# A change to a kernel

A Trainium2 kernel in Tile for eight cores. Each change is traced through the code before it is run; then its result is given, and at the end why.

## The inputs

From the reference program:

~~~python
D_MODEL = 1024
BATCH = 1
SEQ = 512
DEPTH = 1
N_META = 16
GRID_W = 64
Q_BLOCK = 128
EPS = 1e-6
A_HEADS = 8
A_HEAD_DIM = 64
A_QK_WIDTH = A_HEADS * 2 * A_HEAD_DIM
A_V_WIDTH = A_HEADS * 2 * A_HEAD_DIM
B_HEADS = 8
B_KV_HEADS = 2
B_GROUP = B_HEADS // B_KV_HEADS
B_HEAD_DIM = 128
B_Q_WIDTH = B_HEADS * B_HEAD_DIM
B_KV_WIDTH = B_KV_HEADS * B_HEAD_DIM
ROPE_THETA = 10000.0
SPLITS = (A_QK_WIDTH, A_QK_WIDTH, A_V_WIDTH, B_Q_WIDTH, B_KV_WIDTH, B_KV_WIDTH, D_MODEL, D_MODEL)
IN_WIDTH = sum(SPLITS)
N_EXPERTS = 16
EXPERT_FF = 512
CAPACITY_FACTOR = 2
kernel_name = 'hybrid_diffattn_axialgqa_ecmoe_encoder'
_drawn_inputs = setup_float32
def setup_float32(seed: int = 0) -> dict:
    key = jax.random.key(0)
    ks = jax.random.split(key, 24)
    f32 = jnp.float32
    def nrm(k, shape, scale):
        return jax.random.normal(k, shape, f32) * scale
    def gain(k, shape):
        return 1.0 + 0.02 * jax.random.normal(k, shape, f32)
    return {
        'x': nrm(ks[0], (BATCH, SEQ, D_MODEL), 1.0),
        'meta_tokens': nrm(ks[1], (N_META, D_MODEL), 1.0),
        'g_mix': gain(ks[2], (DEPTH, D_MODEL)),
        'w_in': nrm(ks[3], (DEPTH, D_MODEL, IN_WIDTH), D_MODEL ** -0.5),
        'lambda_q1': nrm(ks[4], (DEPTH, A_HEAD_DIM), 0.1),
        'lambda_k1': nrm(ks[5], (DEPTH, A_HEAD_DIM), 0.1),
        'lambda_q2': nrm(ks[6], (DEPTH, A_HEAD_DIM), 0.1),
        'lambda_k2': nrm(ks[7], (DEPTH, A_HEAD_DIM), 0.1),
        'g_subln': gain(ks[8], (DEPTH, 2 * A_HEAD_DIM)),
        'g_qnorm': gain(ks[9], (DEPTH, B_HEAD_DIM)),
        'g_knorm': gain(ks[10], (DEPTH, B_HEAD_DIM)),
        'w_branch_a': nrm(ks[11], (DEPTH, A_V_WIDTH, D_MODEL), A_V_WIDTH ** -0.5),
        'w_branch_b': nrm(ks[12], (DEPTH, B_Q_WIDTH, D_MODEL), B_Q_WIDTH ** -0.5),
        'w_out': nrm(ks[13], (DEPTH, D_MODEL, D_MODEL), D_MODEL ** -0.5),
        'g_ffn': gain(ks[14], (DEPTH, D_MODEL)),
        'w_router': nrm(ks[15], (DEPTH, D_MODEL, N_EXPERTS), D_MODEL ** -0.5),
        'w_gate': nrm(ks[16], (DEPTH, N_EXPERTS, D_MODEL, EXPERT_FF), D_MODEL ** -0.5),
        'w_up': nrm(ks[17], (DEPTH, N_EXPERTS, D_MODEL, EXPERT_FF), D_MODEL ** -0.5),
        'w_down': nrm(ks[18], (DEPTH, N_EXPERTS, EXPERT_FF, D_MODEL), EXPERT_FF ** -0.5),
        'g_final': gain(ks[19], (D_MODEL,)),
    }
def setup_float32(seed=0):
    import zlib
    import numpy as np
    out = dict(_drawn_inputs(seed))
    spreads = {}
    factors = {'g_mix': 3.076,
     'lambda_k1': 3.209,
     'lambda_q2': 3.39,
     'g_subln': 4.672,
     'g_qnorm': 8.0,
     'g_knorm': 8.0,
     'g_ffn': 4.249,
     'g_final': 2.842}
    for name, (base, spread) in spreads.items():
        noise = np.random.default_rng([zlib.crc32(name.encode()), seed]).standard_normal(out[name].shape)
        drawn = base * np.exp(spread * noise) if base else spread * noise
        out[name] = __import__('jax').numpy.asarray(drawn.astype(out[name].dtype))
    for name, factor in factors.items():
        out[name] = (out[name] * factor).astype(out[name].dtype)
    return out
def setup_inputs():
    return {k: jnp.asarray(v).astype(jnp.bfloat16) for k, v in setup_float32(0).items()}
~~~

## The kernel

This version passes the check below. Parts that the changes do not touch are left out, as marked.

~~~python
from contextlib import ExitStack
import ml_dtypes
import numpy as np
from concourse import bass, mybir
F32, F16, BF = mybir.dt.float32, mybir.dt.float16, mybir.dt.bfloat16
ACT = mybir.ActivationFunctionType
ALU = mybir.AluOpType
AX = mybir.AxisListType
GROUPS = [list(range(8))]
EPS = 1e-6
NM = 16
RS = [(i * 128, 128) for i in range(4)] + [(512, 16)]
RP = [slice(0, 128)] * 4 + [slice(96, 112)]
RC = [slice(i * 128, i * 128 + 128) for i in range(4)] + [slice(416, 544)]
def input_shard_spec():
    ax = ("core_a", "core_b", "hbm")
    return {
        "w_gate": (None, ax, None, None),
        "w_up": (None, ax, None, None),
        "w_down": (None, ax, None, None),
    }
def _tables():
    eye = np.zeros((128, 256), np.float32)
    eye[np.arange(128), 64 + np.arange(128)] = 1.0
    iota = np.tile(np.arange(66, dtype=np.float32), (128, 1))
# ... lines 26 to 31 left out
    C = np.stack([cos, cos], 2).reshape(528, 128)
    S = np.stack([-sin, sin], 2).reshape(528, 128)
    def lay(a):
        o = np.zeros((128, 5, 128), np.float32)
        for i, (s, n) in enumerate(RS):
            b = 96 if i == 4 else 0
            o[b:b + n, i] = a[s:s + n]
        return o.reshape(128, 640)
    shared = np.concatenate([eye, iota, np.tile(np.eye(64, dtype=np.float32), (2, 2)), lay(C), lay(S)], 1).astype(np.float32)
# ... lines 41 to 64 left out
def kernel(tc, ins, outs):
# ... lines 66 to 68 left out
    t_shared = nc.inline_tensor(shared_np, name="tab_shared")
    t_own = nc.inline_tensor(own_np, name="tab_own")
# ... lines 71 to 75 left out
    pid = nc.sync.partition_id()
    SY, DV, SC, GP, PE = nc.sync, nc.vector, nc.scalar, nc.gpsimd, nc.tensor
    def act(o, i, f, **k):
        return SC.activation(o, i, f, **k)
    def halves(s, n):
        r = []
        for h in range(2):
            a, b = max(s, 264 * h), min(s + n, 264 * h + 264)
            if a < b:
                r.append((h, a - 264 * h, a - s, b - a))
        return r
    with tc.sbuf_pool(name="c", bufs=1) as cp, tc.sbuf_pool(name="w", bufs=2) as wp, ExitStack() as pstack:
        def T(shape, dt, name, tag=None):
            return cp.tile(shape, dt, name=name, tag=tag or name)
        SAME = {"junk3": "junk", "junk5": "zs", "eth": "rt1", "et": "rt2", "br0": "um", "br1": "zs"}
        def W(shape, dt, tag, bufs=2):
            t = SAME.get(tag, tag)
            return wp.tile(shape, dt, name=tag, tag=t, bufs=1 if t in ("junk", "um", "zs") else bufs)
        ps = {}
        def banks(name, single, pairs):
            pstack.close()
            ps["pool"], ps["n"] = pstack.enter_context(tc.psum_pool(name=name, bufs=8)), (single, pairs)
        def P(shape, dt=F32, c=False):
            if c:
                return ps["c"].tile(shape, dt, name="bankc", tag="bankc", bufs=2)
            return ps["pool"].tile(shape, dt, name="bank", tag="bank", bufs=ps["n"][0])
        def P2():
            return ps["pool"].tile([128, 2, 512], F32, name="pair", tag="pair", bufs=ps["n"][1])
        banks("ps1", 2, 2)
        ps["c"] = pstack.enter_context(tc.psum_pool(name="psc", bufs=2))
        mrb = T([128, 528], F16, "mrb")
        DV.memset(mrb[:], 0.0)
        scr = T([1, 32], BF, "scr")
        act(scr[:, 0:1], mrb[0:1, 0:1], ACT.Exp)
        ibf = T([128, 128], BF, "ibf")
        SY.dma_start(out=ibf[:], in_=t_eye[:, :])
        gv = T([17, 128], BF, "gv")
        SY.dma_start(out=gv[0:8, :], in_=ins["g_mix"][0, :].rearrange("(k p) -> k p", p=128))
        xv = ins["x"][0].rearrange("(i p) d -> p i d", p=128)
        wv = ins["w_in"][0].rearrange("(k p) f -> p k f", p=128)
        xt = [T([128, 4, 256], BF, f"x{j}") for j in range(4)]
        xm = T([128, 1024], BF, "x4")
        MR = RP[4]
        w1 = T([128, 8, 1024], BF, "w1", "m0")
        for j in range(4):
            SC.dma_start(out=xt[j][:], in_=xv[:, :, j * 256:(j + 1) * 256])
            if j == 0:
                SC.dma_start(out=xm[MR, :], in_=ins["meta_tokens"][:, :])
            for k in (2 * j, 2 * j + 1):
                SY.dma_start(out=w1[:, k, 0:512].rearrange("p (g f) -> p g f", g=4),
                             in_=wv[:, k, 0:4096].rearrange("p (g f) -> p g f", g=4)[:, :, bass.ds(pid * 128, 128)])
        xmy = T([66, 1024], BF, "xmy")
        SY.dma_start(out=xmy[0:64, :], in_=ins["x"][0, bass.ds(pid * 64, 64), :])
        SY.dma_start(out=xmy[64:66, :], in_=ins["meta_tokens"][bass.ds(pid * 2, 2), :])
        tab = T([128, 450], F32, "tab")
        SY.dma_start(out=tab[:], in_=t_shared[:, 0:450])
        gqk = T([128, 2, 128], BF, "gqk")
        SY.dma_start(out=gqk[:, 0, :], in_=ins["g_qnorm"][0, :].partition_broadcast(128))
        SY.dma_start(out=gqk[:, 1, :], in_=ins["g_knorm"][0, :].partition_broadcast(128))
        ropeo = T([66, 256], F32, "ropeo")
        SY.dma_start(out=ropeo[:], in_=t_own[bass.ds(pid, 1), :, :].rearrange("a p f -> (a p) f"))
        wkv = T([128, 8, 512], BF, "wkv", "wd")
        SY.dma_start(out=wkv[:], in_=wv[:, :, 4096:4608])
        qe = [T([128, 544], F16, f"qe{m}") for m in range(2)]
        ke = [T([128, 528], F16, f"ke{m}") for m in range(2)]
        for m in range(2):
            eb = 64 - 64 * m
            SY.dma_start(out=qe[m][eb:eb + 64, 0:528], in_=t_qx[bass.ds(pid, 1), :, :].rearrange("a p f -> (a p) f"))
            SY.dma_start(out=ke[m][eb:eb + 64, :], in_=t_kx[:, :])
        dg = T([128, 128], F16, "dg")
        SY.dma_start(out=dg[:], in_=t_diag[:, :])
        per = T([128, 2], F32, "per")
        SY.dma_start(out=per[:], in_=t_per[bass.ds(pid, 1), :, :].rearrange("a p f -> (a p) f"))
        lamv = T([128, 4, 64], BF, "lamv")
        for j, n in enumerate(["lambda_q1", "lambda_k1", "lambda_q2", "lambda_k2"]):
            SY.dma_start(out=lamv[:, j, :], in_=ins[n][0, :].partition_broadcast(128))
        rope = T([128, 1280], F32, "rope")
        SY.dma_start(out=rope[:], in_=t_shared[:, 450:1730])
        for g in range(2):
            SY.dma_start(out=w1[:, :, 512 + g * 128:640 + g * 128], in_=wv[:, :, bass.ds(pid * 128 + 4608 + g * 1024, 128)])
        SY.dma_start(out=gv[8:16, :], in_=ins["g_ffn"][0, :].rearrange("(k p) -> k p", p=128))
        SY.dma_start(out=gv[16:17, :], in_=ins["g_subln"][:, :])
        wr = T([128, 8, 16], BF, "wr")
        SY.dma_start(out=wr[:], in_=ins["w_router"][0].rearrange("(k p) e -> p k e", p=128))
        gff = T([128, 512], BF, "gff")
        for hf in range(2):
            SY.dma_start(out=gff[64 * hf:64 * hf + 64, :], in_=ins["g_ffn"][0, 512 * hf:512 * hf + 512].partition_broadcast(64))
        npiece = [0]
        last = []
        def piece(dst, src):
            if len(last) == 2:
                t = last.pop(0)
                i = npiece[0] % 30
                SY.dma_start(out=scr[0:1, i:i + 1], in_=t)
                npiece[0] += 1
            SY.dma_start(out=dst, in_=src)
            d = dst
            while len(d.shape) > 2:
                d = d[:, 0]
            last.append(d[0:1, 0:1])
# ... lines 176 to 178 left out
        for t, n in ((wa, "w_branch_a"), (wb, "w_branch_b"), (wo, "w_out")):
            for hh in range(4):
                piece(t[:, 2 * hh:2 * hh + 2, :], ins[n][0, 256 * hh:256 * hh + 256, :].rearrange("(k p) f -> p k f", p=128))
        ident = tab[:, 64:192]
        shifted = tab[:, 0:128]
        iota = tab[:, 256:322]
        both = tab[:, 322:450]
        ropeC = rope[:, 0:640].rearrange("p (i f) -> p i f", i=5)
        ropeS = rope[:, 640:1280].rearrange("p (i f) -> p i f", i=5)
        for m in range(2):
            GP.memset(qe[m][:, 528:544], 0.0)
        warm = P([128, 512])
        for _ in range(6):
            PE.matmul(warm[:], mrb[:, 0:128], mrb[:, 0:512], start=True, stop=True)
        i16 = T([128, 128], F16, "i16")
        GP.tensor_copy(i16[:], ibf[:])
        cm = T([64, 16], F16, "cm")
        GP.tensor_tensor(cm[:], i16[0:64, 0:16], i16[0:64, 32:48], ALU.add)
        ones = T([128, 1], F32, "ones")
        GP.memset(ones[:], 1.0)
        nhalf = T([128, 16], F32, "nhalf")
        GP.memset(nhalf[:], -0.5)
        gps = P([128, 8], BF)
        PE.transpose(gps[:], gv[0:8, :], ibf[0:8, 0:8])
        gmix = T([128, 8], F32, "gmix")
        DV.tensor_copy(gmix[:], gps[:])
        def rsqrt(o, ssum, n, np_, cols):
            t = W([128, 16], F32, "rs_t", 4)
            DV.tensor_scalar(t[0:np_, 0:cols], ssum, 1.0 / n, EPS, ALU.mult, ALU.add)
            GP.tensor_tensor(o, t[0:np_, 0:cols], nhalf[0:np_, 0:cols], ALU.pow)
        def a2a(*prs):
            dsts = [d for d, _ in prs]
            with tc.collective(replica_groups=GROUPS, shared_outs=dsts, sems=1) as cc:
                for d, s in prs:
                    cc.remote_dma_broadcast_einops(d, s, remote_sem=cc.sems[0], rearrange="R p S f -> S p R f")
                cc.wait_inc(cc.sems[0], 16 * len(prs), acquire=dsts)
        def gather(dst, src):
            with tc.collective(replica_groups=GROUPS, shared_outs=[dst], sems=1) as cc:
                cc.remote_dma_broadcast_einops(dst, src, remote_sem=cc.sems[0], repeat="R p f -> S p R f")
                cc.wait_inc(cc.sems[0], 16, acquire=[dst])
        uu = T([128, 2, 8, 544], F16, "uu", "m1")
        GP.memset(uu[:, 0, :, 528:544], 0.0)
        uhi, ulo = uu[:, 0], uu[:, 1]
        def usplit(ps, hi, lo, n):
            um = W([128, 8, 66], F32, "um", 1)
            DV.tensor_tensor(um[:, :, 0:n], ps, gmix[:].unsqueeze(2).broadcast_to([128, 8, n]), ALU.mult)
            DV.tensor_copy(hi, um[:, :, 0:n])
            DV.tensor_tensor(lo, um[:, :, 0:n], hi, ALU.subtract)
        psm = P([128, 8, 16], BF)
        for k in range(8):
            PE.transpose(psm[:, k, :], xm[MR, k * 128:(k + 1) * 128], ibf[MR, MR])
        usplit(psm[:], uhi[:, :, 512:528], ulo[:, :, 512:528], 16)
        zf = [P2(), P2()]
        zv = P([128, 512], c=True)
        ssp = T([128, 5, 4], F32, "ssp")
        def xT(k):
            xp = P([128, 512], BF)
            for i in range(4):
                PE.transpose(xp[:, i * 128:(i + 1) * 128], xt[k // 2][:, i, (k % 2) * 128:(k % 2) * 128 + 128], ibf[:])
            act(uhi[:, k, 0:512], xp[:], ACT.Copy, scale=gmix[:, k:k + 1])
            DV.scalar_tensor_tensor(ulo[:, k, 0:512], xp[:], gmix[:, k:k + 1], uhi[:, k, 0:512], ALU.mult, ALU.subtract)
        def squares(j):
            for i in range(4):
                if i % 2:
                    jk = W([128, 256], BF, "junk2")
                    act(jk[:], xt[j][:, i, :], ACT.Square, accum_out=ssp[:, i, j:j + 1])
                else:
                    jk = W([128, 256], BF, "junk4")
                    DV.scalar_tensor_tensor(jk[:], xt[j][:, i, :], 1.0, xt[j][:, i, :], ALU.mult, ALU.mult, accum_out=ssp[:, i, j:j + 1])
        GP.memset(ssp[:, 4, :], 0.0)
        ssx = T([128, 6], F32, "ssx")
        GP.memset(ssx[:, 5:6], 1.0)
        rx = T([128, 6], F32, "rx")
        r2 = T([128, 6], F32, "r2")
        rbc = T([128, 528], F32, "rbc")
        uo = T([128, 2, 8, 66], F16, "uo")
        def norms():
            junk = W([128, 1024], BF, "junk")
            act(junk[MR, :], xm[MR, :], ACT.Square, accum_out=ssp[MR, 4, 0:1])
            junk = W([128, 1024], BF, "junk")
            act(junk[0:66, :], xmy[:], ACT.Square, accum_out=ssx[0:66, 5:6])
            DV.reduce_sum(ssx[:, 0:5], ssp[:], AX.X)
            rsqrt(rx[:], ssx[:], 1024, 128, 6)
            DV.scalar_tensor_tensor(r2[:], rx[:], 1.0 / 128, rx[:], ALU.mult, ALU.mult)
        def rows_u():
            pso = P([128, 8, 66], BF)
            for k in range(8):
                PE.transpose(pso[:, k, :], xmy[:, k * 128:(k + 1) * 128], ibf[0:66, 0:66])
            usplit(pso[:], uo[:, 0], uo[:, 1], 66)
        def rbroadcast():
            rp = P([128, 512])
            rpm = P([128, 16])
            rb = T([128, 2, 5], BF, "rb")
            DV.tensor_copy(rb[:, 0, :], rx[:, 0:5])
            DV.tensor_tensor(rb[:, 1, :], rx[:, 0:5], rb[:, 0, :], ALU.subtract)
            for i, (s, n) in enumerate(RS):
                o = rp[:, s:s + n] if i < 4 else rpm[:]
                for x in range(2):
                    PE.matmul(o, rb[RP[i], x, i:i + 1].broadcast_to([n, 128]), ibf[RP[i], RP[i]], start=(x == 0), stop=(x == 1))
            act(rbc[:, 0:512], rp[:], ACT.Copy)
            act(rbc[:, 512:528], rpm[:], ACT.Copy)
        xT(0)
        for _ in range(6):
            PE.matmul(warm[:], mrb[:, 0:128], mrb[:, 0:512], start=True, stop=True)
        for k in range(8):
            if k < 7:
                xT(k + 1)
            if 1 <= k < 5:
                squares(k - 1)
            if k == 4:
                rows_u()
                norms()
            if k == 6:
                rbroadcast()
            def meta():
                PE.matmul(zf[0][:, 1, 264:392], uhi[:, k, RC[4]], w1[:, k, 256:384], start=False, stop=False)
            if k:
                meta()
            for j in range(2):
                for h in range(2):
                    PE.matmul(zf[j][:, h, 0:264], w1[:, k, j * 128:(j + 1) * 128], uhi[:, k, h * 264:(h + 1) * 264], start=(k == 0), stop=(k == 7))
            if not k:
                meta()
            for i in range(4):
                PE.matmul(zv[:, i * 128:(i + 1) * 128], uhi[:, k, i * 128:(i + 1) * 128], w1[:, k, 256:384], start=(k == 0 and i == 0), stop=(k == 7 and i == 3))
        rb2 = rbc[:].rearrange("p (a f) -> p a f", a=2)
        def two(t):
            return t.rearrange("p (a f) -> p a f", a=2)
        zq = T([128, 5, 128], F32, "zq", "band")
        GP.memset(zq[:, 4, :], 0.0)
        va = T([128, 5, 2, 128], F16, "va")
        GP.memset(va[:, 4], 0.0)
        def z_out(j, m):
            h = slice(64 * m, 64 * m + 64)
            DV.tensor_tensor(two((qe, ke)[j][m][h, 0:528]), zf[j][h, :, 0:264], rb2[h], ALU.mult)
        def v_out():
            act(va[MR, 4, 0, 0:128], zf[0][MR, 1, 264:392], ACT.Copy, scale=rx[MR, 4:5])
            for i in range(4):
                act(va[:, i, 0, 0:128], zv[:, i * 128:i * 128 + 128], ACT.Copy, scale=rx[:, i:i + 1])
        qz = {}
        def qb_mm(k):
            if not k:
                qz[0] = P([128, 512], c=True)
            for i in range(4):
                o = qz[0][:, i * 128:(i + 1) * 128]
                PE.matmul(o, uhi[:, k, i * 128:(i + 1) * 128], w1[:, k, 384:512], start=(k == 0 and i == 0), stop=False)
                PE.matmul(o, ulo[:, k, i * 128:(i + 1) * 128], w1[:, k, 384:512], start=False, stop=(k == 7 and i == 3))
        def qb_meta():
            qz[1] = P([128, 128])
            for k in range(8):
                PE.matmul(qz[1][:], uhi[:, k, RC[4]], w1[:, k, 384:512], start=(k == 0), stop=(k == 7))
        def q_out():
            for i in range(4):
                act(zq[:, i, :], qz[0][:, i * 128:(i + 1) * 128], ACT.Copy, scale=rx[:, i:i + 1])
            act(zq[MR, 4, :], qz[1][MR, :], ACT.Copy, scale=rx[MR, 4:5])
        ls = T([128, 2], F32, "ls")
        le = T([128, 2], F32, "le")
        nlam = T([128, 1], F32, "nlam")
        def lam():
            for x in range(2):
                jk = W([128, 256], BF, "junk4")
                DV.scalar_tensor_tensor(jk[:, 0:64], lamv[:, 2 * x, :], 1.0, lamv[:, 2 * x + 1, :], ALU.mult, ALU.mult, accum_out=ls[:, x:x + 1])
            act(le[:], ls[:], ACT.Exp)
            DV.tensor_tensor(nlam[:], le[:, 1:2], le[:, 0:1], ALU.subtract)
            DV.tensor_scalar(nlam[:], nlam[:], -0.2, None, ALU.add)
            GP.tensor_copy(nsel[32:64, :], nlam[32:64, :])
        def ropetab(oC, oS, iC, iS, g, n, cnt):
            GP.tensor_tensor(oC, iC, g.unsqueeze(1).broadcast_to([n, cnt, 128]), ALU.mult)
            v = "p i (b h f) -> p i b h f"
            for h in range(2):
                so = oS.rearrange(v, b=2, h=2)[:, :, :, h, :]
                si = iS.rearrange(v, b=2, h=2)[:, :, :, h, :]
                sg = g.rearrange("p (b h f) -> p b h f", b=2, h=2)[:, :, 1 - h, :]
                for b in range(2):
                    GP.tensor_tensor(so[:, :, b, :], si[:, :, b, :], sg[:, b, :].unsqueeze(1).broadcast_to([n, cnt, 32]), ALU.mult)
# ... lines 354 to 359 left out
        def sl(i):
            return slice(RS[i][0], RS[i][0] + RS[i][1])
        qk_hi = T([128, 5, 128], F16, "qk_hi")
        qk_lo = T([128, 5, 128], F16, "qk_lo")
        def scores(sr, i, pairs, diag):
            n = RS[i][1]
            dh = [p[0] for p in halves(*RS[i])] if diag and i < 4 else []
            for x, (a, b) in enumerate(pairs):
                fin = x == len(pairs) - 1
                for h in range(2):
                    PE.matmul(sr[0:n, h, 0:264], a[:, sl(i)], b[:, 264 * h:264 * h + 264], start=(x == 0), stop=fin and h not in dh)
            if diag and i < 4:
                for h, c, o, l in halves(*RS[i]):
                    PE.matmul(sr[:, h, c:c + l], i16[:], dg[:, o:o + l], start=False, stop=True)
        def send_T(src, name, gain=None):
            snd = T([128, 8, 66], F16, name + "_s")
            pst = P([128, 8, 66], F16)
            for i, (s, n) in enumerate(RS):
                o = pst[:, 2 * i:2 * i + 2, 0:64] if i < 4 else pst[:, :, 64:66]
                PE.transpose(o, src[0:n, i, :], i16[0:n, 0:n])
            act(snd[:], pst[:], ACT.Copy, scale=gain)
            rcv = T([128, 8, 66], F16, name + "_r")
            a2a((rcv[:], snd[:]))
            return rcv
        ET = mybir.EngineType
        ctl = ExitStack()
        ctl.enter_context(tc.manual_schedule(engines={ET.PE, ET.Activation, ET.DVE}))
        zk = P([128, 512])
        def zk_mm(k, x):
            if x:
                PE.matmul(zk[0:66, 0:256], uo[:, 1, k, :], wkv[:, k, 0:256], start=False, stop=(k == 7))
            else:
                PE.matmul(zk[0:66, :], uo[:, 0, k, :], wkv[:, k, :], start=(k == 0), stop=False)
        gsend = T([128, 8, 2, 66], F16, "gsend")
        gz = {}
        def gate_mm(j, h):
            gz[j, h] = P([128, 264])
            for k in range(8):
                PE.matmul(gz[j, h][:], w1[:, k, 512 + j * 128:640 + j * 128], uhi[:, k, h * 264:(h + 1) * 264], start=(k == 0), stop=(k == 7))
        zs = {}
        def gate_ev(j, h):
            if not h:
                zs[j] = T([128, 528], F32, f"zs{j}", ("gsend2", "uall")[j])
            act(zs[j][:, h * 264:h * 264 + 264], gz[j, h][:], ACT.Copy)
            if h:
                GP.tensor_tensor(zs[j][:], zs[j][:], rbc[:], ALU.mult)
        def gate_out(j):
            z = zs[j]
            act(z[:], z[:], ACT.Tanh, scale=0.5)
            GP.tensor_scalar(gsend[:, :, j, 0:64], z[:, 0:512].rearrange("p (s f) -> p s f", s=8), 0.5, 0.5, ALU.mult, ALU.add)
            GP.tensor_scalar(gsend[:, :, j, 64:66], z[:, 512:528].rearrange("p (s f) -> p s f", s=8), 0.5, 0.5, ALU.mult, ALU.add)
# ... lines 411 to 424 left out
        class Stage:
            def __init__(self, i, rows, m, scale):
                self.i, self.r, self.m, self.scale = i, rows, m, scale
                self.sr, self.nb, self.p, self.l, self.d = {}, {}, {}, {}, {}
            def mx(self, x=0):
                r = self.r
                mx = W([128, 1], F32, "mx", 4)
                DV.reduce_max(mx[r, :], self.sr[x][r, :, 0:264], AX.XY)
                self.nb[x] = W([128, 1], F32, "nbx", 4)
                if self.scale is None:
                    DV.tensor_scalar(self.nb[x][r, :], mx[r, :], rq[r, self.i:self.i + 1], -1.0, ALU.mult, ALU.mult)
                else:
                    DV.tensor_scalar(self.nb[x][r, :], mx[r, :], -self.scale, None, ALU.mult)
            def ex(self, x=0):
                r = self.r
                p = self.p[x] = ptiles[turn["p"] % 6]
                turn["p"] += 1
                l = self.l[x] = W([128, 1], F32, "l", 6)
                sc = rq[r, self.i:self.i + 1] if self.scale is None else self.scale
                act(two(p[r, 0:528]), self.sr[x][r, :, 0:264], ACT.Exp, scale=sc, bias=self.nb[x][r, :], accum_out=l[r, :])
            def rc(self):
                r, m = self.r, self.m
                for x in self.l:
                    base, f = self.norm(x)
                    rl = W([128, 1], F32, "rl", 4)
                    DV.reciprocal(rl[r, :], self.l[x][r, :])
                    d = self.d[x] = W([128, 128], F16, "dl", 4)
                    if f is None:
                        DV.tensor_scalar(d[r, 0:m], base, rl[r, :], None, ALU.mult)
                    else:
                        DV.tensor_scalar(d[r, 0:m], base, rl[r, :], f, ALU.mult, ALU.mult)
            def pre(self, w):
                self.pt = P([128, 4, 128])
                for _ in range(w):
                    PE.matmul(self.pt[:].rearrange("p j f -> p (j f)"), i16[:], mrb[:, 0:512], start=True, stop=True)
            def tr(self, late=False):
                r, m = self.r, self.m
                self.o = P2()[:, 0, 0:256].rearrange("p (a f) -> p a f", a=2) if late else P([128, 2, 128], c=True)
                for j in (4, 0, 1, 2, 3):
                    t = self.pt[:, j, 0:m] if j < 4 else self.o[:, 1, 0:m]
                    for x in self.p:
                        PE.matmul(t, self.p[x][r, RC[j]], self.d[x][r, 0:m], start=(x == 0), stop=(x == len(self.p) - 1))
            def te(self):
                m = self.m
                self.w = wtiles[turn["w"] % 3]
                turn["w"] += 1
                DV.tensor_copy(self.w[MR, 4, 0:m], self.o[MR, 1, 0:m])
                act(self.w[:, 0:4, 0:m], self.pt[:, :, 0:m], ACT.Copy)
        class StageA(Stage):
            def __init__(self, i):
                super().__init__(i, slice(0, 128 if i < 4 else 64), RS[i][1], 0.125)
            def sc(self, x=0):
                sr = self.sr[x] = P2()
                if self.i < 4:
                    scores(sr, self.i, [(qe[x], ke[x])], True)
                else:
                    for m in range(2):
                        for h in range(2):
                            PE.matmul(sr[32 * m:32 * m + 32, h, 0:264], qe[m][:, 512:544], ke[m][:, 264 * h:264 * h + 264], start=True, stop=True)
            def norm(self, x):
                return (i16[:], nlam[:] if x else None) if self.i < 4 else (cm[:], nsel[:])
            def av(self):
                n = self.m
                for j, (_, nj) in enumerate(RS):
                    PE.matmul(self.o[0:n, 0, :], self.w[:, j, 0:n], va[:, j, 0, :], start=(j == 0), stop=(j == 4))
            def oe(self):
                n, i = self.m, self.i
                DV.tensor_copy(t0[0:n, i, :], self.o[0:n, 0, :])
                jk = W([128, 256], BF, "junk2")
                act(jk[0:n, 0:128], t0[0:n, i, :], ACT.Square, accum_out=ssa[0:n, i:i + 1])
        class StageB(Stage):
            def __init__(self, i):
                super().__init__(i, RP[i], RS[i][1], None)
            def sc(self, x=0):
                sr = self.sr[0] = P2()
                for x, (a, b) in enumerate(((qkT["hi"], khi), (qkT["lo"], khi), (qkT["hi"], klo))):
                    for h in range(2):
                        PE.matmul(sr[:, h, 0:264], a[:, RC[self.i]], b[:, 264 * h:264 * h + 264], start=(x == 0), stop=(x == 2))
            def norm(self, x):
                return i16[self.r, self.r], None
            def av(self):
                for j, (_, nj) in enumerate(RS):
                    PE.matmul(self.o[:, 0, 0:self.m], va[:, j, 1, :], self.w[:, j, 0:self.m], start=(j == 0), stop=(j == 4))
            def oe(self):
                i = self.i
                o = self.o[:, 0, 0:self.m]
                if i < 4:
                    DV.tensor_copy(obs[:, 2 * i:2 * i + 2, 0:64], o.rearrange("p (s f) -> p s f", s=2))
                else:
                    DV.tensor_copy(obs[:, :, 64:66], o.rearrange("p (s f) -> p s f", s=8))
        kvs = T([66, 2, 3, 128], F16, "kvs")
        kz = {}
        def k_sq():
            z = zk[0:66, 0:256]
            ss = T([128, 2], F32, "ssk")
            jk = W([128, 256], BF, "junk2")
            for j in range(2):
                act(jk[0:66, 0:128], z[:, j * 128:(j + 1) * 128], ACT.Square, accum_out=ss[0:66, j:j + 1])
            act(kvs[:, :, 2, :], zk[0:66, 256:512].rearrange("p (a f) -> p a f", a=2), ACT.Copy, scale=rx[0:66, 5:6])
            kz["ss"] = ss
        def k_norm():
            ss = kz["ss"]
            t = T([128, 2], F32, "rs_k")
            DV.tensor_scalar(t[0:66, :], ss[0:66, :], r2[0:66, 5:6], EPS, ALU.mult, ALU.add)
            kz["rq"] = T([128, 2], F32, "rqk")
            GP.tensor_tensor(kz["rq"][0:66, :], t[0:66, :], nhalf[0:66, 0:2], ALU.pow)
        def k_rope():
            z = zk[0:66, 0:256]
            t1 = kz["t1"] = W([128, 2, 128], F32, "rt1")
            t2 = W([128, 2, 128], F32, "rt2")
            DV.tensor_tensor(t1[0:66], z.rearrange("p (j f) -> p j f", j=2), goC[:, 0, :].unsqueeze(1).broadcast_to([66, 2, 128]), ALU.mult)
            v = "p j (b h f) -> p j b h f"
            for h in range(2):
                tv = goS[:, 0, :].rearrange("p (b h f) -> p b h f", b=2, h=2)[:, :, h, :].unsqueeze(1).broadcast_to([66, 2, 2, 32])
                zv = z.rearrange("p (j b h f) -> p j b h f", j=2, b=2, h=2)[:, :, :, 1 - h, :]
                DV.tensor_tensor(t2[0:66].rearrange(v, b=2, h=2)[:, :, :, h, :], zv, tv, ALU.mult)
            kz["t2"] = t2
        def k_add():
            t1, t2 = kz["t1"], kz["t2"]
            DV.tensor_tensor(t1[0:66], t1[0:66], t2[0:66], ALU.add)
        def k_split():
            rq2 = T([128, 2], F32, "rqk2")
            DV.tensor_scalar(rq2[0:66, :], kz["rq"][0:66, :], rx[0:66, 5:6], None, ALU.mult)
            for j in range(2):
                t = kz["t1"][0:66, j, :]
                DV.tensor_scalar(kvs[:, j, 0, :], t, rq2[0:66, j:j + 1], None, ALU.mult)
                DV.scalar_tensor_tensor(kvs[:, j, 1, :], t, rq2[0:66, j:j + 1], kvs[:, j, 0, :], ALU.mult, ALU.subtract)
        ksend = T([128, 3, 8, 66], F16, "ksend")
        krp = T([128, 1600], F16, "krecv")
        GP.memset(krp[:, 1584:1600], 0.0)
        kr = krp[:, 0:1584].rearrange("p (x r f) -> p x r f", x=3, r=8)
        def k_send():
            kps = P([128, 2, 3, 66], F16)
            for g in range(2):
                for x in range(3):
                    PE.transpose(kps[:, g, x, :], kvs[:, g, x, :], i16[0:66, 0:66])
            for g in range(2):
                sv = kps[:, g].unsqueeze(2).broadcast_to([128, 3, 4, 66])
                if g:
                    DV.tensor_copy(ksend[:, :, 4 * g:4 * g + 4, :], sv)
                else:
                    act(ksend[:, :, 4 * g:4 * g + 4, :], sv, ACT.Copy)
            a2a(*((kr[:, x], ksend[:, x]) for x in range(3)))
        ssq = T([128, 5], F32, "ssq")
        rq = T([128, 5], F32, "rq")
        def q_sq(*r):
            for i in r:
                jk = W([128, 256], BF, "junk2")
                act(jk[:, 0:128], zq[:, i, :], ACT.Square, accum_out=ssq[:, i:i + 1])
        def q_rope():
            GP.tensor_tensor(gC[:], gC[:], zq[:], ALU.mult)
            v = "p i (b h f) -> p (i b) h f"
            for h in range(2):
                g = gS[:].rearrange(v, b=2, h=2)[:, :, h, :]
                DV.tensor_tensor(g, g, zq[:].rearrange(v, b=2, h=2)[:, :, 1 - h, :], ALU.mult)
        def q_norm():
            rsqrt(rq[:], ssq[:], 128, 128, 5)
            GP.tensor_scalar(rq[:], rq[:], 128 ** -0.5, None, ALU.mult)
        def q_add():
            DV.tensor_tensor(gC[:], gC[:], gS[:], ALU.add)
            act(qk_hi[:], gC[:], ACT.Copy)
        def q_lo():
            DV.tensor_tensor(qk_lo[:], gC[:], qk_hi[:], ALU.subtract)
        qkT = {}
        def q_T(nm_, src):
            qkT[nm_] = T([128, 544], F16, f"qkT{nm_}")
            GP.memset(qkT[nm_][:, 528:544], 0.0)
            pst = P([128, 528], F16)
            for i, (s, n) in enumerate(RS):
                PE.transpose(pst[:, s:s + n], src[RP[i], i, :], i16[RP[i], RP[i]])
            DV.tensor_copy(qkT[nm_][:, 0:528], pst[:])
        khi, klo, vT = (kr[:, x].rearrange("p r f -> p (r f)") for x in range(3))
        def v_T():
            vps = P([128, 5, 128], F16)
            for i, (s, n) in enumerate(RS):
                PE.transpose(vps[:, i, :], krp[:, 1056 + RC[i].start:1056 + RC[i].stop], i16[:])
            act(va[:, 0:4, 1, :], vps[:, 0:4, :], ACT.Copy)
            act(va[MR, 4, 1, :], vps[MR, 4, :], ACT.Copy)
        A = [StageA(i) for i in range(5)]
        B = [StageB(i) for i in range(5)]
        DV.tensor_scalar(dg[:], dg[:], per[:, 0:1], None, ALU.mult)
        z_out(0, 0)
        z_out(0, 1)
        z_out(1, 0)
        z_out(1, 1)
        v_out()
        lam()
        for k in range(6):
            zk_mm(k, 0)
            zk_mm(k, 1)
        A[0].sc(0)
        for k in range(6, 8):
            zk_mm(k, 0)
            zk_mm(k, 1)
        A[0].sc(1)
        A[0].mx(0)
        A[0].ex(0)
        for k in range(4):
            qb_mm(k)
        A[0].mx(1)
        k_sq()
        k_rope()
        A[0].ex(1)
        A[1].sc(0)
        k_norm()
        k_add()
        for k in range(4, 8):
            qb_mm(k)
        A[1].mx(0)
        A[1].sc(1)
        A[1].ex(0)
        k_split()
        A[1].mx(1)
        qb_meta()
        A[1].ex(1)
        k_send()
        q_out()
        A[0].rc()
        L = A + B
        oa = T([128, 5, 128], F16, "oa")
        def extra(i):
            if i == 2:
                q_sq(0, 1, 2, 3, 4)
                q_rope()
                q_norm()
                gate_ev(0, 0)
            if i == 3:
                q_add()
                gate_ev(0, 1)
                gate_out(0)
            if i == 4:
                gate_ev(1, 0)
                q_lo()
                q_T("hi", qk_hi)
                q_T("lo", qk_lo)
            if i == 5:
                gate_ev(1, 1)
                gate_out(1)
                grecv = T([128, 8, 132], F16, "grecv")
                a2a((grecv[:], gsend[:].rearrange("p s a f -> p s (a f)")))
                return grecv
            if i == 6:
                v_T()
                gps2 = P([128, 18], BF)
                PE.transpose(gps2[:, 0:17], gv[:], ibf[0:17, 0:17])
                DV.tensor_scalar(gsub8[:], gps2[:, 16:17], 0.8, None, ALU.mult)
                DV.tensor_copy(gffs[:], gps2[:, 8:16])
            if i == 7:
                rra = T([128, 5], F32, "rra")
                rsqrt(rra[:], ssa[:], 128, 128, 5)
                GP.tensor_tensor(oa[:], t0[:], rra[:].unsqueeze(2).broadcast_to([128, 5, 128]), ALU.mult)
                GP.tensor_tensor(wrg[:], wr[:], gffs[:].unsqueeze(2).broadcast_to([128, 8, 16]), ALU.mult)
            if i == 9:
                return send_T(oa, "oa", gsub8[:])
        gsub8 = T([128, 1], F32, "gsub8")
        gffs = T([128, 8], F32, "gffs")
        wrg = T([128, 8, 16], F32, "wrg")
        got = {}
        gr = None
        bt = [W([128, 2, 4, 66], F32, "br0", 1), W([128, 2, 4, 66], F32, "br1", 1)]
        def branch(a, hf, wt, src):
            y = P([128, 4, 66])
            for m in range(4):
                mm = hf * 4 + m
                for h in range(8):
                    PE.matmul(y[:, m, :], wt[:, h, mm * 128:(mm + 1) * 128], src[:, h, :], start=(h == 0), stop=(h == 7))
            DV.tensor_tensor(bt[a][:, hf], y[:], gr[:, hf * 4:hf * 4 + 4, a, :], ALU.mult)
        for i in range(2, 13):
            cur = L[i] if i < 10 else None
            twice = i < 4
            back = L[i - 3] if i >= 3 else None
            if cur:
                cur.sc(0)
            if i < 6:
                gate_mm((i - 2) // 2, i % 2)
            if i < 12:
                L[i - 2].pre(0)
            if back and i < 10:
                back.av()
            if cur:
                cur.mx(0)
            if twice:
                cur.sc(1)
            if i <= 10:
                L[i - 1].rc()
            if cur:
                cur.ex(0)
            if i < 12:
                L[i - 2].tr(i >= 10)
            if i >= 10:
                back.av()
            if back:
                back.oe()
            if twice:
                cur.mx(1)
                cur.ex(1)
            if i < 12:
                L[i - 2].te()
            got[i] = extra(i)
        grecv, oar = got[5], got[9]
        obr = T([128, 8, 66], F16, "ob_r")
        a2a((obr[:], obs[:]))
        gr = grecv[:].rearrange("p r (a f) -> p r a f", a=2)
        branch(0, 0, wa, oar)
        branch(0, 1, wa, oar)
        ctl.close()
        wg = T([128, 2, 8, 512], BF, "wg", "m0")
        wu = T([128, 2, 8, 512], BF, "wu", "m1")
        wd = T([128, 2, 4, 1024], BF, "wd")
        def expert_load(e):
            for t, n, K in ((wg, "w_gate", 8), (wu, "w_up", 8), (wd, "w_down", 4)):
                for hh in range(2):
                    piece(t[:, e, hh * K // 2:(hh + 1) * K // 2], ins[n][0, e, hh * K * 64:(hh + 1) * K * 64, :].rearrange("(k p) f -> p k f", p=128))
        expert_load(0)
        for t, K in ((wg, 8), (wu, 8), (wd, 4)):
            for hh in range(2):
                GP.tensor_copy(t[0:1, 1, hh * K // 2, 0:1], obr[0:1, 0, 0:1])
# ... lines 742 to 750 left out
        def keep_warm(n):
            wp_ = P([128, 512])
            for _ in range(n):
                PE.matmul(wp_[:], i16[:], mrb[:, 0:512], start=True, stop=True)
# ... lines 755 to 791 left out
        ex = T([66, 16], F32, "ex")
# ... lines 793 to 836 left out
        S = T([128, 8, 2, 66], F16, "S")
# ... lines 838 to 933 left out
~~~

## The check

Each version is built for the chip and then run in the instruction-level simulator with its race detector on. The run must end, and the outputs must be finite and agree with the reference within bounds. A version can fail by a data race, a semaphore race, a deadlock, NaN or inf, wrong values, a read of memory that it has not written, or a refusal by the build. The simulator fills memory that was never written with NaN and refuses most reads of bytes that still belong to an earlier tile. Tile gives a tile its slot at its first write; tiles of one tag take their slots in the order in which the code first writes them, while other ready work may be reordered; a deadlock over slots is found when the kernel is built. The race detector takes semaphore waits and drains, with what follows from them, as order. Queue order serves between TensorE's matmuls and transposes, except in the row-tile case below; on another engine it does not order a compute instruction's write after an earlier compute instruction's read, whatever the distance. It also counts as data races, when nothing orders them, two engines on one PSUM bank and 32-partition quadrant, reads included; two matmuls from different row tiles of one tiling mode into one bank and quadrant; and two Pool instructions in which different Q7 cores both read or both write the same 16 partitions, the cores being counted from each operand's start partition. A wait on an engine's compute instruction covers its earlier compute instructions. Most reads of SBUF or PSUM bytes last written under another tensor's name are refused, padding included.

## Change 1, to the kernel above

~~~diff
--- before.py
+++ after.py
@@ -127,13 +127,6 @@
         xmy = T([66, 1024], BF, "xmy")
         SY.dma_start(out=xmy[0:64, :], in_=ins["x"][0, bass.ds(pid * 64, 64), :])
         SY.dma_start(out=xmy[64:66, :], in_=ins["meta_tokens"][bass.ds(pid * 2, 2), :])
-        tab = T([128, 450], F32, "tab")
-        SY.dma_start(out=tab[:], in_=t_shared[:, 0:450])
-        gqk = T([128, 2, 128], BF, "gqk")
-        SY.dma_start(out=gqk[:, 0, :], in_=ins["g_qnorm"][0, :].partition_broadcast(128))
-        SY.dma_start(out=gqk[:, 1, :], in_=ins["g_knorm"][0, :].partition_broadcast(128))
-        ropeo = T([66, 256], F32, "ropeo")
-        SY.dma_start(out=ropeo[:], in_=t_own[bass.ds(pid, 1), :, :].rearrange("a p f -> (a p) f"))
         wkv = T([128, 8, 512], BF, "wkv", "wd")
         SY.dma_start(out=wkv[:], in_=wv[:, :, 4096:4608])
         qe = [T([128, 544], F16, f"qe{m}") for m in range(2)]
@@ -146,6 +139,11 @@
         SY.dma_start(out=dg[:], in_=t_diag[:, :])
         per = T([128, 2], F32, "per")
         SY.dma_start(out=per[:], in_=t_per[bass.ds(pid, 1), :, :].rearrange("a p f -> (a p) f"))
+        gqk = T([128, 2, 128], BF, "gqk")
+        SY.dma_start(out=gqk[:, 0, :], in_=ins["g_qnorm"][0, :].partition_broadcast(128))
+        SY.dma_start(out=gqk[:, 1, :], in_=ins["g_knorm"][0, :].partition_broadcast(128))
+        ropeo = T([66, 256], F32, "ropeo")
+        SY.dma_start(out=ropeo[:], in_=t_own[bass.ds(pid, 1), :, :].rearrange("a p f -> (a p) f"))
         lamv = T([128, 4, 64], BF, "lamv")
         for j, n in enumerate(["lambda_q1", "lambda_k1", "lambda_q2", "lambda_k2"]):
             SY.dma_start(out=lamv[:, j, :], in_=ins[n][0, :].partition_broadcast(128))
@@ -153,6 +151,8 @@
         SY.dma_start(out=rope[:], in_=t_shared[:, 450:1730])
         for g in range(2):
             SY.dma_start(out=w1[:, :, 512 + g * 128:640 + g * 128], in_=wv[:, :, bass.ds(pid * 128 + 4608 + g * 1024, 128)])
+        tab = T([128, 450], F32, "tab")
+        SY.dma_start(out=tab[:], in_=t_shared[:, 0:450])
         SY.dma_start(out=gv[8:16, :], in_=ins["g_ffn"][0, :].rearrange("(k p) -> k p", p=128))
         SY.dma_start(out=gv[16:17, :], in_=ins["g_subln"][:, :])
         wr = T([128, 8, 16], BF, "wr")
@@ -187,9 +187,14 @@
         ropeS = rope[:, 640:1280].rearrange("p (i f) -> p i f", i=5)
         for m in range(2):
             GP.memset(qe[m][:, 528:544], 0.0)
-        warm = P([128, 512])
-        for _ in range(6):
-            PE.matmul(warm[:], mrb[:, 0:128], mrb[:, 0:512], start=True, stop=True)
+        ET = mybir.EngineType
+        ctl = ExitStack()
+        ctl.enter_context(tc.manual_schedule(engines={ET.PE, ET.Activation, ET.DVE}))
+        warm = P([128, 512], c=True)
+        def warm_up(n):
+            for _ in range(n):
+                PE.matmul(warm[:], mrb[:, 0:128], mrb[:, 0:512], start=True, stop=True)
+        warm_up(5)
         i16 = T([128, 128], F16, "i16")
         GP.tensor_copy(i16[:], ibf[:])
         cm = T([64, 16], F16, "cm")
@@ -198,10 +203,6 @@
         GP.memset(ones[:], 1.0)
         nhalf = T([128, 16], F32, "nhalf")
         GP.memset(nhalf[:], -0.5)
-        gps = P([128, 8], BF)
-        PE.transpose(gps[:], gv[0:8, :], ibf[0:8, 0:8])
-        gmix = T([128, 8], F32, "gmix")
-        DV.tensor_copy(gmix[:], gps[:])
         def rsqrt(o, ssum, n, np_, cols):
             t = W([128, 16], F32, "rs_t", 4)
             DV.tensor_scalar(t[0:np_, 0:cols], ssum, 1.0 / n, EPS, ALU.mult, ALU.add)
@@ -224,12 +225,7 @@
             DV.tensor_tensor(um[:, :, 0:n], ps, gmix[:].unsqueeze(2).broadcast_to([128, 8, n]), ALU.mult)
             DV.tensor_copy(hi, um[:, :, 0:n])
             DV.tensor_tensor(lo, um[:, :, 0:n], hi, ALU.subtract)
-        psm = P([128, 8, 16], BF)
-        for k in range(8):
-            PE.transpose(psm[:, k, :], xm[MR, k * 128:(k + 1) * 128], ibf[MR, MR])
-        usplit(psm[:], uhi[:, :, 512:528], ulo[:, :, 512:528], 16)
         zf = [P2(), P2()]
-        zv = P([128, 512], c=True)
         ssp = T([128, 5, 4], F32, "ssp")
         def xT(k):
             xp = P([128, 512], BF)
@@ -253,20 +249,20 @@
         rbc = T([128, 528], F32, "rbc")
         uo = T([128, 2, 8, 66], F16, "uo")
         def norms():
-            junk = W([128, 1024], BF, "junk")
-            act(junk[MR, :], xm[MR, :], ACT.Square, accum_out=ssp[MR, 4, 0:1])
+            DV.reduce_sum(ssx[:, 0:5], ssp[:], AX.X)
+            rsqrt(rx[:, 0:5], ssx[:, 0:5], 1024, 128, 5)
+        def norms_own():
             junk = W([128, 1024], BF, "junk")
             act(junk[0:66, :], xmy[:], ACT.Square, accum_out=ssx[0:66, 5:6])
-            DV.reduce_sum(ssx[:, 0:5], ssp[:], AX.X)
-            rsqrt(rx[:], ssx[:], 1024, 128, 6)
-            DV.scalar_tensor_tensor(r2[:], rx[:], 1.0 / 128, rx[:], ALU.mult, ALU.mult)
+            rsqrt(rx[:, 5:6], ssx[:, 5:6], 1024, 128, 1)
+            DV.scalar_tensor_tensor(r2[:, 5:6], rx[:, 5:6], 1.0 / 128, rx[:, 5:6], ALU.mult, ALU.mult)
         def rows_u():
             pso = P([128, 8, 66], BF)
             for k in range(8):
                 PE.transpose(pso[:, k, :], xmy[:, k * 128:(k + 1) * 128], ibf[0:66, 0:66])
             usplit(pso[:], uo[:, 0], uo[:, 1], 66)
         def rbroadcast():
-            rp = P([128, 512])
+            rp = P([128, 512], c=True)
             rpm = P([128, 16])
             rb = T([128, 2, 5], BF, "rb")
             DV.tensor_copy(rb[:, 0, :], rx[:, 0:5])
@@ -277,17 +273,32 @@
                     PE.matmul(o, rb[RP[i], x, i:i + 1].broadcast_to([n, 128]), ibf[RP[i], RP[i]], start=(x == 0), stop=(x == 1))
             act(rbc[:, 0:512], rp[:], ACT.Copy)
             act(rbc[:, 512:528], rpm[:], ACT.Copy)
+        squares(0)
+        gps = P([128, 8], BF)
+        PE.transpose(gps[:], gv[0:8, :], ibf[0:8, 0:8])
+        gmix = T([128, 8], F32, "gmix")
+        DV.tensor_copy(gmix[:], gps[:])
         xT(0)
-        for _ in range(6):
-            PE.matmul(warm[:], mrb[:, 0:128], mrb[:, 0:512], start=True, stop=True)
+        psm = P([128, 8, 16], BF)
+        for k in range(8):
+            PE.transpose(psm[:, k, :], xm[MR, k * 128:(k + 1) * 128], ibf[MR, MR])
+        usplit(psm[:], uhi[:, :, 512:528], ulo[:, :, 512:528], 16)
+        squares(1)
+        junk = W([128, 1024], BF, "junk")
+        act(junk[MR, :], xm[MR, :], ACT.Square, accum_out=ssp[MR, 4, 0:1])
+        warm_up(3)
+        zv = P([128, 512], c=True)
         for k in range(8):
             if k < 7:
                 xT(k + 1)
-            if 1 <= k < 5:
-                squares(k - 1)
+            if k == 1:
+                squares(2)
             if k == 4:
+                squares(3)
+                norms()
+            if k == 5:
                 rows_u()
-                norms()
+                norms_own()
             if k == 6:
                 rbroadcast()
             def meta():
@@ -381,9 +392,6 @@
             rcv = T([128, 8, 66], F16, name + "_r")
             a2a((rcv[:], snd[:]))
             return rcv
-        ET = mybir.EngineType
-        ctl = ExitStack()
-        ctl.enter_context(tc.manual_schedule(engines={ET.PE, ET.Activation, ET.DVE}))
         zk = P([128, 512])
         def zk_mm(k, x):
             if x:
@@ -554,12 +562,12 @@
         GP.memset(krp[:, 1584:1600], 0.0)
         kr = krp[:, 0:1584].rearrange("p (x r f) -> p x r f", x=3, r=8)
         def k_send():
-            kps = P([128, 2, 3, 66], F16)
+            kps = [P([128, 3, 66], F16), P([128, 3, 66], F16)]
             for g in range(2):
                 for x in range(3):
-                    PE.transpose(kps[:, g, x, :], kvs[:, g, x, :], i16[0:66, 0:66])
+                    PE.transpose(kps[g][:, x, :], kvs[:, g, x, :], i16[0:66, 0:66])
             for g in range(2):
-                sv = kps[:, g].unsqueeze(2).broadcast_to([128, 3, 4, 66])
+                sv = kps[g][:].unsqueeze(2).broadcast_to([128, 3, 4, 66])
                 if g:
                     DV.tensor_copy(ksend[:, :, 4 * g:4 * g + 4, :], sv)
                 else:
@@ -635,40 +643,42 @@
         A[1].ex(0)
         k_split()
         A[1].mx(1)
+        k_send()
         qb_meta()
         A[1].ex(1)
-        k_send()
-        q_out()
         A[0].rc()
         L = A + B
         oa = T([128, 5, 128], F16, "oa")
         def extra(i):
             if i == 2:
-                q_sq(0, 1, 2, 3, 4)
+                q_out()
                 q_rope()
-                q_norm()
                 gate_ev(0, 0)
             if i == 3:
                 q_add()
+                q_sq(0, 1, 2, 3, 4)
+                q_norm()
                 gate_ev(0, 1)
+            if i == 4:
+                q_lo()
+                gate_ev(1, 0)
                 gate_out(0)
-            if i == 4:
-                gate_ev(1, 0)
-                q_lo()
                 q_T("hi", qk_hi)
                 q_T("lo", qk_lo)
             if i == 5:
                 gate_ev(1, 1)
+            grecv = None
+            if i == 6:
                 gate_out(1)
                 grecv = T([128, 8, 132], F16, "grecv")
                 a2a((grecv[:], gsend[:].rearrange("p s a f -> p s (a f)")))
-                return grecv
             if i == 6:
                 v_T()
                 gps2 = P([128, 18], BF)
                 PE.transpose(gps2[:, 0:17], gv[:], ibf[0:17, 0:17])
                 DV.tensor_scalar(gsub8[:], gps2[:, 16:17], 0.8, None, ALU.mult)
                 DV.tensor_copy(gffs[:], gps2[:, 8:16])
+                return grecv
             if i == 7:
                 rra = T([128, 5], F32, "rra")
                 rsqrt(rra[:], ssa[:], 128, 128, 5)
@@ -721,7 +731,7 @@
             if i < 12:
                 L[i - 2].te()
             got[i] = extra(i)
-        grecv, oar = got[5], got[9]
+        grecv, oar = got[6], got[9]
         obr = T([128, 8, 66], F16, "ob_r")
         a2a((obr[:], obs[:]))
         gr = grecv[:].rearrange("p r (a f) -> p r a f", a=2)
~~~

### Trace

1. The diff, hunk by hunk.
 - DMA hunks 1 to 3: `tab`, `gqk`, `ropeo` load later on the SP queue; tiles and shapes are unchanged.
 - Warm hunk: `ctl` / `manual_schedule` for PE, Activation and DVE opens earlier; `warm` moves to tag `bankc`; 5 matmuls instead of 6.
 - `gps` / `gmix` and `psm` / `usplit` move lower; `zv` is created lower.
 - `norms` is split: `rx[:, 0:5]`, and `norms_own` for column 5; `r2` is written only in column 5.
 - `rbroadcast`: `rp` moves from tag `bank` to `bankc`.
 - Prologue and k loop: new order of `squares`, `xT(0)`, `psm`, `warm_up(3)`, `rows_u`, `norms_own`.
 - The old `manual_schedule` opening is removed.
 - `k_send`: one `kps` tile becomes two, both of tag `bank`.
 - Main order: `k_send` goes before `qb_meta`; `q_out` leaves the prologue and enters `extra(2)`.
 - `extra`: `q_sq`, `q_norm`, `gate_out` and the `grecv` exchange shift by one step; `got[5]` becomes `got[6]`.

2. DMA moves. Does any reader come before the new writes? `ident = tab[:, 64:192]` and its companions are views taken after the `T()` calls, and all printed readers follow the loads in code order. Tile then makes the reader wait on the DMA. The users of `gqk` and `ropeo` sit partly in left-out lines 354 to 359, which follow as well. This closes.

3. PSUM budget. `banks("ps1", 2, 2)` gives `bank` 2 slots and `pair` 2 slots of two banks each; `bankc` has 2. The sum is 2 + 4 + 2 = 8 banks, and the Trainium skill's PSUM page gives 8 banks per partition. No tag can have had a third `bank` slot beside these.

4. `bankc` tiles by first write: `warm` (slot 0), `zv` (slot 1), `rp`, `qz[0]`, then the `o` of each stage up to `L[7]`. `rp` at k=6 needs a slot while `zv` is live; `warm` ends with `warm_up(3)` and has no reader, so `rp` gets slot 0. `qz[0]` is first written after `v_out()` has read `zv`, and after `rbc` was copied from `rp`. A[0]'s `o` takes the remaining slot. A[1]'s `o` at i=3 needs `qz[0]` to be released by `q_out`, now in `extra(2)`, one trip earlier. `bankc` closes.

5. `bank` tiles in the prologue: `gps`, `xp(0)`, `psm`, `xp(1)` ... `xp(6)`, `pso`, `xp(7)`, `rpm`. Each is read by ACT or DVE instructions placed directly after its writes, so at most two are live. For trip k=0, `xT(1)` writes after `gps` and `xp(0)` have been read. In trip k=5, `pso` follows `xp(6)`; in trip k=6, `rpm` follows `xp(7)`. `rbroadcast` needs `rx[:, 0:5]` from `norms` at k=4, which is earlier on both DVE and Pool. No cycle appears.

6. Split norms: is anything read unwritten? `ssp[:, 0:4]` is filled by `squares(0..3)`, the last at k=4 just before `norms()`. `ssp[:, 4, :]` has `GP.memset` plus the `MR` write. `ssx[:, 5:6]` has a memset of 1.0, then rows 0:66. The printed reader of `r2` is `r2[0:66, 5:6]`, which is written. This closes for the printed lines.

7. `k_send`. `zk` holds one `bank` slot until `k_sq` and `k_rope` have read it; both precede `k_send` in code. `kps[0]` takes the free slot and `kps[1]` takes the other. Readers are ACT for g=0 and DVE for g=1, placed before `A[1].ex(1)` on ACT. Then `qb_meta` first writes `qz[1] = P([128, 128])`, tag `bank`, in a slot freed by one of those copies. So far no wait points forward.

8. Who releases `qz[1]`? Its only reader is `act(zq[MR, 4, :], qz[1][MR, :], ACT.Copy, scale=rx[MR, 4:5])` in `q_out`. Before the change `q_out()` stood ahead of the loop. Now it is the first call of `extra(2)`, at the end of trip i=2.

9. Trip i=2 on TensorE, in order: `cur.sc(0)` (pair), `gate_mm(0, 0)`, `L[0].pre(0)`, `cur.sc(1)`, `L[0].tr()`. `gate_mm(0, 0)` first writes `gz[0, 0]`, tag `bank`; it takes the slot that the other `kps` tile has left. Both `bank` slots are now held: `qz[1]` and `gz[0, 0]`. `pre(0)` calls `self.pt = P([128, 4, 128])` but its loop runs 0 times, so `pt` gets its slot in `tr`.

10. In `tr` the order is `(4, 0, 1, 2, 3)`: j=4 goes to `self.o` (`bankc`, free by step 4), and j=0 is the first write of `pt`, a third `bank` tile. Which release can serve it? `gz[0, 0]` is read by `act(zs[j][:, h * 264:h * 264 + 264], gz[j, h][:], ACT.Copy)` in `gate_ev(0, 0)`, also in `extra(2)`. `qz[1]` is read by `q_out` in `extra(2)`. Both are ACT instructions.

11. ACT order in trip i=2: `cur.ex(0)`, `cur.ex(1)`, then `L[0].te()` with `act(self.w[:, 0:4, 0:m], self.pt[:, :, 0:m], ACT.Copy)`, then `extra(2)`: four copies of `qz[0]`, the copy of `qz[1]`, and `gate_ev`. The `te` copy needs `pt` written by TensorE. TensorE needs a slot freed by an ACT instruction behind that copy. This is a cycle: `pt` write, then `te` copy, then `q_out` / `gate_ev`, then slot release, then `pt` write.

12. Could ACT run `q_out` before `te`? `manual_schedule` names `ET.Activation` and `ET.PE`, so these engines keep code order over this stretch, and the Trainium skill's PSUM page gives ScalarE a strict FIFO queue. Could `banks` have been called again in left-out lines with more slots? It begins with `pstack.close()`, which would end `ps1` while `zf` is still to be read by `z_out`, so such a call is unlikely. The count for the old order checks: with `qz[1]` released before the loop, trip i=2 held only `gz[0, 0]` and `pt`, which is 2 of 2.

13. Remaining places. `q_sq` after `q_add` reads `zq`, which `q_rope` does not overwrite. `gate_out(0)` follows `gate_ev(0, 1)`, and `gate_out(1)` at i=6 follows `gate_ev(1, 1)` at i=5. `extra(6)` returns `grecv`, and `got[6]` reads it. No fault appears there, and all lie after the cycle.

14. Weighing: the single finding is the slot cycle on tag `bank` in trip i=2, with three live tiles for two slots and both releases behind the blocked ACT copy. It does not depend on timing, since both orders are fixed. A deadlock over slots is found while the kernel is built, so it comes before any simulated value. The forecast is a deadlock.

Verdict before the run: it deadlocks (chance of passing: 4 in 100).

### Result

The version deadlocked.

~~~text
concourse.bass_interp.DeadlockException: Deadlock detected!
Tile bank_723 (needed by I-746, InstMatmult from kernel.py::474) is waiting for a slot of tag 'bank' (without tag= or offset=, a tile's tag is its name) of pool 'ps1' (bufs=2); all of that tag's slots are held by bank_684, bank_714.
Tile wg_1258 (needed by I-1262, InstDMACopy from kernel.py::171) is waiting for a slot of tag 'm0' of pool 'c' (bufs=1); all of that tag's slots are held by w1_121.
Tile wu_1259 (needed by I-1266, InstDMACopy from kernel.py::171) is waiting for a slot of tag 'm1' of pool 'c' (bufs=1); all of that tag's slots are held by uu_218.
Tile gfin_1291 (needed by I-1292, InstDMACopy from kernel.py::755) is waiting for a slot of tag 'rbc' of pool 'c' (bufs=1); all of that tag's slots are held by rbc_228.
If the tiles on a line above must be live at the same time, raise bufs= for their tag or give some of them another tag.
Core 0, ins I-747, InstMatmult from kernel.py::474 deadlocked waiting for instruction I-746, InstMatmult from kernel.py::474 to start in instruction I-747
Core 0, ins I-748, InstMatmult from kernel.py::474 deadlocked waiting for instruction I-747, InstMatmult from kernel.py::474 to start in instruction I-748
Core 0, ins I-752, InstMatmult from kernel.py::474 deadlocked waiting for instruction I-751, InstMatmult from kernels/tile_own_8
~~~

## Trying a fix

Steps 8 to 11 found this fault: the message's `bank_723` is likely `pt` at I-746, and `bank_684` and `bank_714` are likely `qz[1]` and `gz[0, 0]`. The repair releases `qz[1]` before trip 2; its meta copy alone moves ahead, so the rest of `q_out` keeps its place.

~~~diff
--- before.py
+++ after.py
@@ -342,4 +342,5 @@
             for i in range(4):
                 act(zq[:, i, :], qz[0][:, i * 128:(i + 1) * 128], ACT.Copy, scale=rx[:, i:i + 1])
+        def q_meta_out():
             act(zq[MR, 4, :], qz[1][MR, :], ACT.Copy, scale=rx[MR, 4:5])
         ls = T([128, 2], F32, "ls")
@@ -647,4 +648,5 @@
         qb_meta()
         A[1].ex(1)
+        q_meta_out()
         A[0].rc()
         L = A + B
~~~

With the copy of `qz[1]` behind `A[1].ex(1)` on ACT, trip 2 holds only `gz[0, 0]` and `pt`, two of two. The four copies of `qz[0]` still release its `bankc` slot before the second `o` in trip 3, and later trips hold one gate tile and one `pt`. The space total is unchanged. The risk is a fault that the deadlock hid: `zq` of tag `band` now lives into `extra(3)`, and a left-out tile may want that slot, or a race may show. Chance of passing: 82 in 100.

The patched version was refused by the build.

~~~text
(Matmult: I-1473)Source Kernel "test_kernel:timed_kernel"File "kernel.py",line 795 [INTERNAL_ERROR] [NCC_IBIR151] PSUM partition on transpose matrix multiplication outputs must be 0, got partition 64 instead! - Please open a support ticket at https:/issues/new. You may also be able to obtain more information using the 'XLA_IR_DEBUG' and 'XLA_HLO_DEBUG' environment variables.
~~~

### A second try, on top of the first

The slot deadlock no longer shows, and the version reached the chip build: another fault that it hid now shows. NCC_IBIR151 refuses I-1473, a TensorE transpose at line 795 whose PSUM output starts at partition 64, where only 0 is accepted. The change and the first patch add 12 lines ahead of it, so it was line 783, inside 755 to 791, which are left out. No printed edit touches that line, so what set the refusal off is not established. The line is likely a float32 transpose through `PE`, as `ident` is float32 and no printed transpose is. A repair has to reach partition 64 without transpose mode. A plain matmul with the identity gives `in.T @ identity`, and `PE` is the printed place that such a line passes through.

~~~diff
--- before.py
+++ after.py
@@ -75,5 +75,11 @@
     t_kx = nc.inline_tensor(kx_np, name="tab_kx")
     pid = nc.sync.partition_id()
-    SY, DV, SC, GP, PE = nc.sync, nc.vector, nc.scalar, nc.gpsimd, nc.tensor
+    SY, DV, SC, GP = nc.sync, nc.vector, nc.scalar, nc.gpsimd
+    class PE:
+        matmul = nc.tensor.matmul
+        def transpose(o, i, eye):
+            if o.dtype == F32 and i.dtype == F32:
+                return nc.tensor.matmul(o, i, eye, start=True, stop=True)
+            return nc.tensor.transpose(o, i, eye)
     def act(o, i, f, **k):
         return SC.activation(o, i, f, **k)
~~~

If line 795 is a float32 `PE.transpose`, it becomes a matmul into the same partitions, and the refusal for transposes no longer applies. The printed transposes are all bf16 or fp16 and keep their path, so the slot counts stay. The risk is large: the refused line may be of another type or form, and a float32 matmul may round where the transpose did not. Failure is more likely than a pass. Chance of passing: 14 in 100.

The patched version passed the check.

The passing run confirms that the slot deadlock and the refusal are both gone: the meta copy alone, ahead of the loop, frees the `bank` slot, and `q_out` otherwise stays in `extra(2)`. That line 795 was a float32 `PE.transpose` was a guess at left-out lines, which the pass bears out. The first try's count of one gate tile and one `pt` is right only through trip 5, as `gate_mm` is called only for `i < 6`, and in trip 4 it leaves out the two `pst` tiles of `q_T`. The second try's sentence that a repair has to reach partition 64 is too strict: the message would also allow a transpose whose output starts at partition 0, if the left-out readers were changed to match. The patch is wider than the refusal: every float32 transpose through `PE` loses transpose mode, at partition 0 too. The patched version was not run on a chip.

## Why change 1 failed

The code's order plus the slot count in the message decide the first fault: on an engine that `manual_schedule` keeps in code order, a tile's slot cannot come from a read that stands behind an instruction needing that tile. Before the change, `q_out()` ahead of the loop left only `gz[0, 0]` and `pt` live in trip i=2, 2 of 2.

The deadlock hid a second fault, a refusal by the chip build. Its rule comes from the message of the build: the refused TensorE transpose had to write PSUM from partition 0. A plain matmul with the identity is not held to it. Why the kernel before the change was not refused for the same unchanged line, the printed lines do not show.

On a chip. The build stops while the instructions are being ordered, so no program exists and nothing reaches a chip.

The trace in hindsight. The forecast was right, and by the real cause. Steps 8 to 11 decided it and hold. Step 3's sum, 2 + 4 + 2 = 8 banks, holds. Step 12's doubt, a further call of `banks` in left-out lines, is settled by the message: pool `ps1` with bufs=2 was still in force. Step 2 leaned on left-out lines for `gqk` and `ropeo`. Step 13's later trips did not run in this version; they ran in the patched version, which passed. The trace did not foresee the stalled waits on `m0`, `m1` and `rbc`, which likely follow from the same stall. Nor did it foresee the refusal of a transpose at partition 64, which showed once the deadlock was gone and lies in lines that are left out.

To carry over. When the last read of a tile moves later on an engine kept in code order, count the live tiles of its tag at each first write in between. Where they exceed the slots, check that at least one read that frees a slot does not stand behind an instruction that needs the waiting tile.
